# A change to a kernel

A Trainium2 kernel in raw Bass. Each change is traced through the code before it is run; then its result is given, and at the end why.

## The inputs

From the reference program:

~~~python
D_MODEL = 1024
BATCH = 1
SEQ = 256
DEPTH = 2
HEAD_DIM = 64
MIX_WIDTH = D_MODEL
MOBA_HEADS = 6
MLSTM_HEADS = 4
SWA_Q_HEADS = 6
SWA_KV_HEADS = 2
MOBA_WIDTH = MOBA_HEADS * HEAD_DIM
MLSTM_WIDTH = MLSTM_HEADS * HEAD_DIM
SWA_Q_WIDTH = SWA_Q_HEADS * HEAD_DIM
SWA_KV_WIDTH = SWA_KV_HEADS * HEAD_DIM
MOBA_BLOCK = 256
MOBA_TOPK = 3
MOBA_Q_CHUNK = 64
MLSTM_CHUNK = 64
CONV_WIDTH = 4
SWA_WINDOW = 128
ROPE_THETA = 10000.0
D_FF = 4 * D_MODEL
NORM_EPS = 1e-6
IN_SPLITS = (MOBA_WIDTH, MOBA_WIDTH, MOBA_WIDTH, SWA_Q_WIDTH, SWA_KV_WIDTH, SWA_KV_WIDTH, 2 * MLSTM_WIDTH, MLSTM_WIDTH, MLSTM_WIDTH, MLSTM_HEADS, MLSTM_HEADS)
IN_WIDTH = sum(IN_SPLITS)
GRID_W = 64
CTX_LEN = 256
N_Q_HEADS = 8
N_KV_HEADS = 2
GQA_GROUP = N_Q_HEADS // N_KV_HEADS
ATTN_WIDTH = N_Q_HEADS * HEAD_DIM
KV_WIDTH = N_KV_HEADS * HEAD_DIM
CONV_GROUPS = 4
CONV_WIDTH_2 = CONV_GROUPS * 64
CONV_K = 3
FOURIER_GROUPS = 4
FOURIER_GROUP_DIM = 64
N_BRANCHES = 3
D_FF_2 = 4 * D_MODEL
Q_BLOCK = 128
def setup_inputs(seed=0):
    out = dict(first_inputs(seed))
    for name, value in second_inputs(seed + 1).items():
        if name != "x":
            out[name + "_2"] = value
    return out
def setup_inputs(seed=0):
    import zlib
    import numpy as np
    out = dict(_drawn_inputs(seed))
    spreads = {}
    factors = {'conv_b': 4.109,
     'igate_b': 41.654,
     'mlstm_norm': 4.577,
     'moba_q_norm': 8.0,
     'moba_k_norm': 8.0,
     'swa_q_norm': 8.0,
     'swa_k_norm': 8.0,
     'swa_sinks': 3.645,
     'ctx_2': 8.0,
     'c_ctx_2': 3.045,
     'b_mod_2': 4.688,
     'g_norm1_2': 4.441,
     'g_norm2_2': 3.526,
     'g_q_2': 8.0,
     'g_k_2': 8.0}
    for name, (base, spread) in spreads.items():
        noise = np.random.default_rng([zlib.crc32(name.encode()), seed]).standard_normal(out[name].shape)
        drawn = base * np.exp(spread * noise) if base else spread * noise
        out[name] = __import__('jax').numpy.asarray(drawn.astype(out[name].dtype))
    for name, factor in factors.items():
        out[name] = (out[name] * factor).astype(out[name].dtype)
    return out
~~~

## The kernel

This version passes the check below. Parts that the changes do not touch are left out, as marked.

~~~python
from contextlib import ExitStack
from itertools import islice
import numpy as np
import concourse.bass as bass
from concourse import mybir
F32 = mybir.dt.float32
F32R = mybir.dt.float32r
ALU = mybir.AluOpType
ACT = mybir.ActivationFunctionType
AX_X = mybir.AxisListType.X
P = 128
D = 1024
KT = D // P
S = 256
NT = S // P
DEPTH = 2
DH = 64
FF = 4 * D
EPS = 1e-6
ISC = DH ** -0.5
MOBA_H, ML_H, SWA_H, SWA_KV = 6, 4, 6, 2
C_MQ, C_MV, C_SQ, C_SV = 0, 2 * MOBA_H * DH, 3 * MOBA_H * DH, 3 * MOBA_H * DH + (SWA_H + SWA_KV) * DH
# ... lines 23 to 29 left out
ZW = Z_GATE + 2 * ML_H
# ... lines 31 to 35 left out
RAW_N, HL_N = 6, 4
CW = 2048
LOG = 264
SW = 8 * LOG
SPLIT_LEAD = 3
# ... lines 41 to 47 stand in the diff
GATE_EVACS = (3, 3, 4, 6, 7, 8)
UC2 = 19
N_F, N_Q, N_K, N_V = 0, 256, 768, 896
M_SH, M_SC, M_GT = (0, 24), (8, 32), (16, 40)
# ... lines 52 to 67 left out
        self.c_in = self.m_in.next
        self.m_o = Slot(self.c_in + 11, 4)
        self.c_o = self.m_o.next
        self.c_mlp = self.c_o + 4
# ... lines 72 to 75 left out
class Pass:
    def __init__(self, p):
        self.p, self.layer, self.stream = p, (0, 0, 1)[p], (1, 0, 0)[p]
        mini = p == 2
        self.mini = mini
# ... lines 81 to 83 left out
        self.c_in = self.m_in.next
        self.m_o = Slot(self.c_in + 12, 2 if mini else 3, 2)
        self.c_o = self.c_in + 23 + self.m_o.n
        self.c_mlp = self.c_o + 4
        self.m_mlp = Slot(self.c_mlp + 1, not mini)
# ... lines 89 to 95 stand in the diff
        self.mlp = DEPTH + p
        self.qk = p + mini
        self.att = 16 * p
    def ck(self, k):
        return self.c_in + k + min(max(k - MOD_K, 0), self.m_o.n)
# ... lines 101 to 114 left out
NO_SLOT = Slot(0, 0)
MOD_AT = frozenset(m.at(j) for k in LAYERS + PASSES for m in ((k.m_in, k.m_o) if k in LAYERS else (k.m_in, k.m_o, k.m_mlp)) for j in range(m.n))
SPLITS = [c for c in range(PASSES[-1].end) if c not in MOD_AT]
NTH = {c: i for i, c in enumerate(SPLITS)}
# ... lines 119 to 125 left out
K_ID, K_ONE, K_TRI = 0, 128, 256
K_M = 384
# ... lines 128 to 138 left out
    low = np.float32(-1e30)
# ... lines 140 to 147 left out
    rows = np.repeat(np.arange(S // 64, dtype=np.float32)[:, None] * inv2, 64, axis=0)
# ... lines 149 to 167 left out
def build(nc, a, out):
    with ExitStack() as ctx:
        at = [16512]
        def sb(name, shape, dt=F32, where=None):
            size = 4 * int(np.prod(shape[1:]))
            offset = at[0] if where is None else where
            if where is None:
                at[0] += (size + 31) // 32 * 32
            return nc.alloc_sbuf_tensor_at(name, shape, dt, offset=offset)
        def sem(name):
            return ctx.enter_context(nc.semaphore(name))
        at_raw = at[0]
        RAW = sb("RAW", [P, RAW_N, SW])
        HI = sb("HI", [P, HL_N, SW], F32R)
        LO = sb("LO", [P, RAW_N, SW], F32R, at_raw)
        X = sb("X", [P, NT, D])
        at_ah = at[0]
        AHL = sb("AHL", [P, KT, 2, S], F32R)
        AH, AL = AHL[:, :, 0, :], AHL[:, :, 1, :]
        at_yn = at[0]
        YN = sb("YN", [P, NT, D])
        at_z = at[0]
        Z = sb("Z", [P, NT, ZW])
# ... lines 191 to 194 left out
        PM = sb("PM", [P, 2, 512])
        at_pt = at[0]
        PTS = sb("PTS", [P, 2, 512])
        CT = sb("CT", [P, K_W])
        PAR = sb("PAR", [P, 256])
        MOD = sb("MOD", [P, DEPTH, 48, 2])
        MN = sb("MN", [P, DEPTH, ML_H * DH])
        IFB = sb("IFB", [P, DEPTH, 2 * ML_H])
        SK = sb("SK", [P, DEPTH, SWA_H])
# ... lines 204 to 213 left out
        NB = sb("NB", [P, MOBA_H + SWA_H, 2])
        SUM = sb("SUM", [P, MOBA_H + SWA_H, 2])
        SKE = sb("SKE", [P, SWA_H, 2])
        RIN = sb("RIN", [P, MOBA_H + SWA_H, 2])
# ... lines 218 to 224 left out
        DEN = sb("DEN", [P, NT, 4])
        SCL = sb("SCL", [P, DEPTH, 2, KT, 2])
# ... lines 227 to 232 stand in the diff
        XP = sb("XP", [P, 4, S + 3])
        CV = sb("CV", [P, 4, S])
# ... lines 235 to 241 stand in the diff
        ROWS4 = sb("ROWS4", [P, 512], F32, at_scratch + 2048)
        TMP = sb("TMP", [P, 2, 512], F32, at_pm)
        U2 = sb("U2", [P, 2, 512], F32, at_pm)
        RL = sb("RL", [P, 2, 512], F32, at_pt)
        DG = sb("DG", [P, NT, ML_H, P], F32, at_ptm)
# ... lines 247 to 261 left out
        CTX = sb("CTX", [P, NT, D])
# ... lines 263 to 275 left out
        IDM = CT[:, K_ID:K_ID + P]
        ONES = CT[:, K_ONE:K_ONE + P]
        TRI = CT[:, K_TRI:K_TRI + P]
        PS = ctx.enter_context(nc.psum_tensor("PS", [P, 8, 512], F32))
# ... lines 280 to 286 left out
        s_used = sem("chunk_used")
        s_gfree = sem("group_evacuated")
        s_ufree = sem("ubank_evacuated")
# ... lines 290 to 306 left out
        s_src = sem("transpose_source")
        s_tp = sem("transposed")
        s_thi = sem("activation_high")
        s_tlo = sem("activation_low")
# ... lines 311 to 314 left out
        s_qtc = sem("qk_transposed_copied")
        s_s = sem("scores")
        s_sm = sem("scores_masked")
        s_nb = sem("row_max")
        s_e = sem("exp_done")
# ... lines 320 to 328 stand in the diff
        s_ga = sem("gate_abs")
        s_gl = sem("gate_log")
# ... lines 331 to 343 left out
        s_h = sem("mlstm_h")
# ... lines 345 to 467 left out
                    lambda k: MOD[:, q.layer, M_SH[n] + k, stream:stream + 1])
        def pair_of(k):
# ... lines 470 to 475 stand in the diff
            sp.dma_start(X[:, :, :], a["x"][0].rearrange("(t p) d -> p t d", p=P)).then_inc(s_xin, 16)
            def const(dst, src):
                sp.dma_start(dst, src).then_inc(s_cst, 16)
            sp.dma_start(IFB[:, :, 0:4], a["igate_b"].partition_broadcast(P)).then_inc(s_ifb, 16)
            sp.dma_start(IFB[:, :, 4:8], a["fgate_b"].partition_broadcast(P)).then_inc(s_ifb, 16)
# ... lines 481 to 494 left out
            def rows(dst, src):
                sp.dma_start(dst, src.partition_broadcast(P)).then_inc(s_row, 16)
                n_row[0] += 1
            def parameter_rows():
                sp.dma_start(CT[:, K_M:K_W], a["constants"][:, K_M:K_W]).then_inc(s_row, 16)
# ... lines 500 to 505 left out
            for l in range(DEPTH):
                for k, (src, kt, n) in enumerate(chunks1(l)):
                    c = LAYERS[l].m_in.c + k
                    load(c, src, kt, n)
                    if c == 2:
# ... lines 511 to 517 stand in the diff
                for k, (src, kt, n) in enumerate(chunks2(q)):
                    c = q.c - q.mini + k
                    load(c, src, kt, n)
            sp.wait_ge(s_out, 32)
        @block.gpsimd
        def _(pool):
# ... lines 524 to 548 left out
        def _(act):
            def cast(dst, src):
                return nc.scalar.copy(dst, src)
            chain = [0]
            def link(ins):
                chain[0] += 1
                ins.then_inc(s_av, 1)
                act.wait_ge(s_av, chain[0])
# ... lines 557 to 590 left out
            def high(n, scale=None, shift=None, steps=range(4)):
                for s in steps:
                    act.wait_ge(s_tp, n + s - steps[0] + 1)
                    dst = AH[:, 2 * s:2 * s + 2, :]
                    if scale is None:
                        cast(dst, PS[:, norm_bank(n, s), :].rearrange("p (a n) -> p a n", a=2)).then_inc(s_thi, 1)
                        continue
                    whole = vector_scales(s, shift)
                    out = dst if whole else TMP[:, s % 2, :].rearrange("p (a n) -> p a n", a=2)
                    for j in range(2):
                        last = nc.scalar.activation(out[:, j, :],
                                                    PS[:, norm_bank(n, s), 256 * j:256 * j + 256], ACT.Identity,
                                                    scale=scale(2 * s + j),
                                                    bias=0.0 if shift is None else shift(2 * s + j))
                    if whole:
                        last.then_inc(s_thi, 1)
                    else:
                        link(last)
                        cast(dst, out).then_inc(s_thi, 1)
# ... lines 610 to 624 left out
            def mlp(q, c, u, late=NO_SLOT):
                e = EARLY.get(q)
                for i in range(4):
                    for j in range(8):
# ... lines 629 to 645 left out
                        if j < 4:
                            if wide(i, j):
                                act.wait_ge(s_ufree, u + 4 * i + j + 1 + 2)
                                up = U2[:, j % 2, :]
                            else:
                                act.wait_ge(s_used, c + 8 * i + j + late.n + 1 + HL_N)
# ... lines 652 to 655 left out
                                                 RL[:, j % 2, :], ACT.Square).then_inc(s_hh, 1)
                        if i == 0 and j == 0:
# ... lines 658 to 664 stand in the diff
                else:
                    sum_squares(X, g0 + 2, L.m_in)
# ... lines 667 to 680 left out
                for k in range(8):
# ... lines 682 to 685 left out
                    if k in (1, 2):
# ... lines 687 to 690 left out
                        for q in (2 * j, 2 * j + 1):
                            tap, bias = 92 + 16 * l + q, 112 + 4 * l + q
                            last = nc.scalar.activation(CV[:, q, :], PS[:, 4 + j, 256 * (q % 2):256 * (q % 2) + 256],
                                                        ACT.Identity, scale=PAR[:, tap:tap + 1],
                                                        bias=PAR[:, bias:bias + 1])
# ... lines 696 to 706 left out
                    if k == 6:
# ... lines 708 to 710 left out
                        nc.scalar.activation(ME[:, :, :, :], ME[:, :, :, :], ACT.Exp).then_inc(s_mex, 1)
                        act.wait_ge(s_mem, l + 1)
                        nc.scalar.activation(GT2[:, :, :], GT2[:, :, :], ACT.Exp, scale=-1.0).then_inc(s_exm, 1)
                    if k == 7:
                        copy_group(1, c0 + k, Z[:, :, 768:1280], 512)
                def turned(j):
                    w = 512 if j < 5 else 256
                    act.wait_ge(s_qt, 6 * l + j + 1)
                    cast(QKT[:, 2 * j:2 * j + w // 256, :].rearrange("p a n -> p (a n)"),
                         PS[:, QT_BANK[j], 0:w]).then_inc(s_qtc, 1)
                def weights_turned(j):
                    act.wait_ge(s_mt, 3 * l + j + 1)
                    cast(PTM[:, j, :, :].rearrange("p a n -> p (a n)"), PS[:, 3, :]).then_inc(s_mtc, 1)
# ... lines 724 to 740 stand in the diff
                turned(0)
                turned(1)
# ... lines 743 to 745 left out
                copy_group(0, c0 + 9, Z[:, :, 1280:1792], 512)
                exps(1)
                weights_turned(1)
                act.wait_ge(s_gfree, g0 + 7)
                nc.scalar.activation(QK[:, :, 12:NQK, :].rearrange("p t h d -> p t (h d)"),
# ... lines 751 to 764 stand in the diff
                for j in range(3, 6):
                    turned(j)
# ... lines 767 to 792 stand in the diff
                act.wait_ge(s_qt2, j + 1)
                cast(KTB[:, :, S * ctx:S * ctx + S],
                     PS[:, bank, :].rearrange("p (a n) -> p a n", a=2)).then_inc(s_qc2, 1)
            def gate_diagonals(q, n, dg):
                act.wait_ge(s_modc, 12 * q.layer + 6 * n + 6)
                for k in range(8):
                    last = nc.scalar.activation(dg[:, k, :], IDM, ACT.Identity,
                                                scale=MOD[:, q.layer, M_GT[n] + k, q.stream:q.stream + 1])
                last.then_inc(s_dgb, 1)
            def gate_rows(n, banks, factor):
                act.wait_ge(s_gt, n + 1)
                for j in range(2):
                    last = nc.scalar.activation(GTB[:, 512 * j:512 * j + 512], PS[:, banks[j], :], ACT.Identity,
                                                scale=factor)
# ... lines 807 to 966 left out
            for half in range(2):
                act.wait_ge(s_gfree, LP.g + GR2 - 1 + half + 2)
# ... lines 969 to 972 left out
        def _(dve):
            chain = [0]
            def link(ins):
                chain[0] += 1
# ... lines 977 to 983 stand in the diff
                dve.wait_ge(s_hi, NTH[c] + 1)
                n = chunk_words(c)
                tt(LO[:, c % RAW_N, 0:n], RAW[:, c % RAW_N, 0:n], HI[:, NTH[c] % HL_N, 0:n].bitcast(F32),
                   ALU.subtract).then_inc(s_lo, 1)
# ... lines 988 to 990 left out
            def norm(n, m, src):
                dve.wait_ge(s_ss, n + 1)
                stt(MS[:, 0:2], SSQ[:, 0, :], EPS, SSQ[:, 1, :], ALU.add, ALU.add).then_inc(s_ms, 1)
# ... lines 994 to 997 left out
            def low(n, scale=None, shift=None, steps=range(4)):
                for s in steps:
                    d = 2 * s
                    hi = AH[:, d:d + 2, :].bitcast(F32)
                    lo = AL[:, d:d + 2, :]
                    dve.wait_ge(s_thi, n + s - steps[0] + 1)
                    full = PS[:, norm_bank(n, s), :] if scale is None else TMP[:, s % 2, :]
                    full = full.rearrange("p (a n) -> p a n", a=2)
                    if scale is not None and shift is not None and vector_scales(s, shift):
                        for j in range(2):
                            last = ts(TMP[:, s % 2, 256 * j:256 * j + 256], PS[:, norm_bank(n, s), 256 * j:256 * j + 256],
                                      scale(d + j), shift(d + j), ALU.mult, ALU.add)
                        link(last)
                    if scale is not None and shift is None:
                        for j in range(2):
                            last = stt(lo[:, j, :], PS[:, norm_bank(n, s), 256 * j:256 * j + 256], scale(d + j), hi[:, j, :],
                                       ALU.mult, ALU.subtract)
                        last.then_inc(s_tlo, 1)
                    else:
                        tt(lo, full, hi, ALU.subtract).then_inc(s_tlo, 1)
# ... lines 1018 to 1063 left out
            def mlp(q, c, u, m, later=None):
                e = EARLY.get(q)
                for i in range(4):
                    for j in range(8):
# ... lines 1068 to 1083 left out
                        if j < 4:
# ... lines 1085 to 1094 left out
                            tt(HIDL[:, j // 2, cols:cols + 2, :].rearrange("p a n -> p (a n)"),
                               U2[:, j % 2, :], hid.bitcast(F32), ALU.subtract).then_inc(s_hl, 1)
# ... lines 1097 to 1105 left out
            split(0)
            low(0, lambda k: PAR[:, k:k + 1])
            for c in range(1, SPLIT_LEAD):
# ... lines 1109 to 1115 stand in the diff
                    spare(L.m_in, 1)
                    low(4 * t0, lambda k: PAR[:, 8 * l + k:8 * l + k + 1])
                    spare(L.m_in, 2, 3)
                runs = ((0, 12, Z[:, :, 0:768], ((0, 6), (6, 12))),
                        (12, NQK, Z[:, :, C_SQ:C_SV], ((12, 18), (18, 20))))
                def parts(r):
                    h1, h2, z, gains = runs[r]
                    return QK[:, :, h1:h2, :], z.rearrange("p t (h d) -> p t h d", d=DH), h2 - h1, gains
                def first_squares():
# ... lines 1125 to 1127 left out
                    ts(MS[:, 32:48], MS[:, 32:48], 1.0 / DH, EPS, ALU.mult, ALU.add).then_inc(s_msa, 1)
                def qk_squares(r):
                    q, z, n, _ = parts(r)
# ... lines 1131 to 1236 left out
                def weigh():
                    dve.wait_ge(s_mex, l + 1)
                    dve.wait_ge(s_ms3, l + 1)
                    for j in range(3):
                        for b in range(2):
                            m = ME[:, j, b:ML_H:2, :]
                            col = 256 * (j % 2)
# ... lines 1244 to 1264 stand in the diff
                            ts(NB[:, h, :], MX[:, h % 2, :], -ISC, None, ALU.mult).then_inc(s_nb, 1)
                        else:
                            ts(NB[:, h, :], MX[:, h % 2, :], -ISC, NSK[:, l, h - 6:h - 5], ALU.mult,
                               ALU.min).then_inc(s_nb, 1)
                def probabilities(pair):
                    if 6 * l + pair:
                        dve.wait_ge(s_o, 6 * l + pair + 1)
                    for h in (2 * pair, 2 * pair + 1):
                        dve.wait_ge(s_pt, h0 + h + 1 + 2)
                        nc.vector.tensor_copy(PTS[:, h % 2, 0:384], PS[:, 6 + h % 2, 0:384]).then_inc(s_pe, 1)
# ... lines 1275 to 1289 stand in the diff
                o = PS[:, 0:2, 0:260].rearrange("p t (h d) -> p t h d", h=ML_H)
                link(nc.vector.tensor_copy(DEN[:, :, :], o[:, :, :, DH]))
                link(stt(GT1[:, :, :], DEN[:, :, :], -1.0, DEN[:, :, :], ALU.mult, ALU.max))
                link(tt(DEN[:, :, :], GT1[:, :, :], GT2[:, :, :], ALU.max))
                link(nc.vector.reciprocal(DEN[:, :, :], DEN[:, :, :]))
                link(tt(hm, o[:, :, :, 0:DH], DEN[:, :, :].unsqueeze(3).to_broadcast((P, NT, ML_H, DH)),
                        ALU.mult))
# ... lines 1297 to 1332 stand in the diff
                gain = lambda k: PAR[:, 16 + 8 * l + k:17 + 8 * l + k]
                ahead(L.c_o)
# ... lines 1335 to 1344 stand in the diff
            norm_scales(0, 1)
            dve.wait_ge(s_pad, 1)
            def head_squares(q, n, h1):
# ... lines 1348 to 1351 left out
                ts(MS[:, 0:w], MS[:, 0:w], 1.0 / DH, EPS, ALU.mult, ALU.add).then_inc(s_ms, 1)
# ... lines 1353 to 1543 left out
        def _(pe):
# ... lines 1545 to 1552 left out
            def transposes(source, n, src, steps=range(4), m=NO_SLOT, bank=2, first=0, free=0, idle=()):
                if m.here:
                    if free:
                        pe.wait_ge(s_gfree, free)
                    for j in range(3):
                        mod_chunk(m, j, bank)
                if idle:
                    idle_products(*idle[0])
                pe.wait_ge(s_src, source + 1)
                for s in range(len(steps)):
                    if m.here and s == 2:
                        mod_chunk(m, 3, bank)
                        if idle:
                            idle_products(*idle[1])
                    if n:
                        pe.wait_ge(s_tlo, n + s + 1)
                    for k in range(2):
                        for t in range(NT):
                            col = 128 * (2 * (s + first) + k)
                            last = nc.tensor.transpose(PS[:, norm_bank(n, s + first), 256 * k + 128 * t:256 * k + 128 * t + 128],
                                                       src[:, t, col:col + 128], IDM)
                    last.then_inc(s_tp, 1)
                return n
            def residual_turned(free, n, steps):
                pe.wait_ge(s_gfree, free)
                for s in steps:
                    pe.wait_ge(s_tlo, n + s + 1)
                    for k in range(2):
                        for t in range(NT):
                            col = 128 * (2 * s + k)
                            last = nc.tensor.transpose(PS[:, 6 + s % 2, 256 * k + 128 * t:256 * k + 128 * t + 128],
                                                       X[:, t, col:col + 128], IDM)
                    last.then_inc(s_tp, 1)
# ... lines 1586 to 1588 left out
            def arrived(c):
                pe.wait_ge(s_lo, NTH[c] + 1)
            def slot(c, kt, n):
                hi = HI[:, NTH[c] % HL_N, 0:kt * n].rearrange("p (a n) -> p a n", a=kt)
                lo = LO[:, c % RAW_N, 0:kt * n].rearrange("p (a n) -> p a n", a=kt)
                return hi, lo
# ... lines 1595 to 1666 left out
            def half_group(c, pair, h, n=512, ts=None):
                tokens_out(c, 2 * pair, 4, n, AH[:, 4 * h:4 * h + 4, :], AL[:, 4 * h:4 * h + 4, :], h == 0, h == 1,
                           ts, 4 * h)
# ... lines 1670 to 1688 left out
            def mlp(q, c, u, m, ts, free=None, tiles=None):
# ... lines 1690 to 1692 left out
                for i in range(4):
                    for j in range(2 if free and i == 0 else 0, 4):
                        pe.wait_ge(s_ufree, u + 4 * i + j + 1)
                        first = i == 0 and j == 0
# ... lines 1697 to 1705 left out
                    if i == 0 and q >= DEPTH:
                        pe.wait_ge(s_gtc, 2 * (q - DEPTH) + 2)
                    for j in range(4):
# ... lines 1709 to 1712 left out
                        if e and i == 3 and j == 0:
                            pe.wait_ge(s_ufree, u + 4 * i + 2 + 1 + 2)
                        if e and i == 3 and j < 3:
# ... lines 1716 to 1722 stand in the diff
                tokens_out(c0, 0, KT, LOG, AH, AL, True, True, ts)
                for j in range(2):
                    pe.wait_ge(s_ufree, u0 + j + 1)
                    features_out(c0 + 1 + j, 4 + j, AH, AL)
# ... lines 1727 to 1752 left out
                def scores(pair):
                    pe.wait_ge(s_sm, h0 + 2 * pair + 2)
                    for t in range(NT):
                        for h in (2 * pair, 2 * pair + 1):
                            r = 64 * (h % 2)
                            if h < MOBA_H:
                                q, k = QKT[r:r + 64, h // 2, :], QKT[r:r + 64, 3 + h // 2, :]
                            else:
                                kv = (h - 6) // 3
                                q = QKT[r:r + 64, 6 + (h - 6) // 2, :]
                                k = QKT[r:r + 64, 9 if kv == h % 2 else 10, :]
                            if t == 0:
                                mm(PS[:, 4 + h % 2, 0:128], q[:, 0:128], k[:, 0:128], start=True, stop=True)
                            else:
                                mm(PS[:, 4 + h % 2, 128:384], q[:, 128:256], k, start=True,
# ... lines 1768 to 1790 stand in the diff
                half_group(c0 + 4, 1, 1)
                pe.wait_ge(s_gfree, g0 + 3)
                tokens_out(c0 + 5, 0, KT, 256, AH, AL, True, True)
                pe.wait_ge(s_gfree, g0 + 4)
                half_group(c0 + 6, 1, 0)
                half_group(c0 + 7, 1, 1)
                pe.wait_ge(s_gfree, g0 + 5)
                half_tile(c0 + 8, 0, 0, 0)
                pe.wait_ge(s_lqk, l + 1)
                pe.wait_ge(s_ufree, u0 + 2 + 2)
                for j, (t, s) in enumerate(((0, 0), (1, 0), (1, 1))):
                    for h in range(ML_H):
                        r = 64 * (h % 2)
                        col = 256 * (j % 2) + 128 * (h // 2)
# ... lines 1805 to 1820 left out
                pe.wait_ge(s_qtc, 6 * l + 3 + 2)
# ... lines 1822 to 1824 left out
                pe.wait_ge(s_gfree, g0 + 7)
# ... lines 1826 to 1830 left out
                tokens_out(c0 + 10, 0, KT, 256, AH, AL, True, True, tiles=(1,))
                turn(2)
# ... lines 1833 to 1840 stand in the diff
                    o0, o1 = PS[:, 0, 65 * n:65 * n + 65], PS[:, 1, 65 * n:65 * n + 65]
                    mm(o0, PTM[:, 0, n, :], V65[:, 0, n, :], start=True, stop=True)
                    mm(o1, PTM[:, 1, n, :], V65[:, 0, n, :], start=True, stop=False)
                    last = mm(o1, PTM[:, 2, n, :], V65[:, 1, n, :], start=False, stop=True)
# ... lines 1845 to 1847 left out
                pe.wait_ge(s_pe, h0 + 6 + 2)
                turn_qk(3)
                turn_qk(4)
                pe.wait_ge(s_qtc, 6 * l + 4 + 2)
                turn_qk(5)
                pe.wait_ge(s_qtc, 6 * l + 6 + 2)
# ... lines 1854 to 1885 stand in the diff
                    for k in range(2):
                        for t in range(NT):
# ... lines 1888 to 1898 left out
            def merge_tile(q, t, n):
# ... lines 1900 to 1902 left out
                hi, lo = slot(c, kt, D if b < 2 else 512)
# ... lines 1904 to 1911 left out
                for j in range(kt):
                    th, tl = (w[:, 2 * b + j, 128 * t:128 * t + 128] for w in (AH, AL))
# ... lines 1914 to 1918 left out
            def output_tile(q, t, half, h):
                c = q.c_o + 2 * half + h
                arrived(c)
                hi, lo = slot(c, 4, 512)
# ... lines 1923 to 2115 left out
~~~

## The check

Each version is built for the chip and then run in the instruction-level simulator with its race detector on. The run must end, and the outputs must be finite and agree with the reference within bounds. A version can fail by a data race, a semaphore race, a deadlock, NaN or inf, wrong values, a read of memory that it has not written, or a refusal by the build. The simulator fills memory that was never written with NaN and refuses most reads of bytes that still belong to an earlier tile.

## Change 1, to the kernel above

~~~diff
--- before.py
+++ after.py
@@ -41,7 +41,7 @@
 N1 = 11 + 4 + 32
 GR1 = 10
 UC1 = 18
-SRC1 = 4
+SRC1 = 3
 GR2 = 11
 MOD_K = 11
 MERGE_BANK = (0, 1, 3, 4)
@@ -89,7 +89,7 @@
         self.end = self.c_mlp + 32 + self.m_mlp.n
         self.g = GR1 * DEPTH + GR2 * p + mini
         self.u = UC1 * DEPTH + UC2 * p
-        self.t = 12 * DEPTH + 4 * p + 4 * mini
+        self.t = 8 * DEPTH + 4 * p + 4 * mini
         self.src = SRC1 * DEPTH + p + mini
         self.norm = 2 * DEPTH + p + mini
         self.pow = 5 * DEPTH + 4 * p + 2 * mini
@@ -227,6 +227,7 @@
         NM2 = sb("NM2", [P, QH, 2])
         SM2 = sb("SM2", [P, QH, 2])
         RN2 = sb("RN2", [P, QH, 2])
+        PMB = sb("PMB", [P, 2, 384])
         at_scratch = at[0]
         QK = sb("QK", [P, NT, NSL, DH])
         HM = sb("HM", [P, NT, ML_H * DH], F32, at_scratch)
@@ -235,7 +236,7 @@
         ME = sb("ME", [P, 3, ML_H, P])
         at_ptm = at[0]
         PTM = sb("PTM", [P, 3, ML_H, P])
-        V65 = sb("V65", [P, NT, ML_H, DH + 1], F32, at_ah)
+        V65 = sb("V65", [P, NT, ML_H, DH + 1], F32, at_yn + 4 * (MOBA_H + ML_H) * DH)
         PR0 = sb("PR0", [P, P], F32, at_z)
         PR1 = sb("PR1", [P, P], F32, at_z + 512)
         ROWS = sb("ROWS", [P, 512], F32, at_yn)
@@ -320,9 +321,14 @@
         s_pt = sem("probs_transposed")
         s_pe = sem("probs_copied")
         s_o = sem("head_output")
-        s_oe = sem("head_output_copied")
-        s_ske = sem("sink_in")
-        s_sko = sem("sink_exp")
+        s_ok = sem("first_heads_kept")
+        s_oh = sem("head_output_high")
+        s_oe = sem("head_output_split")
+        s_ri = sem("sink_sums_inverted")
+        s_ps = sem("probs_scaled")
+        s_ht = sem("mlstm_h_turned")
+        s_hth = sem("mlstm_h_high")
+        s_htl = sem("mlstm_h_low")
         s_cv = sem("conv_done")
         s_sg = sem("conv_sigmoid")
         s_lqk = sem("mlstm_qk")
@@ -470,6 +476,12 @@
             return 2 * (k - 11)
         def head_tile(v):
             return 2 * (v // 4) + v % 2, v % 4 // 2
+        def probs(h):
+            return PM[:, h % 2, 0:384] if h // 2 % 2 == 0 else PMB[:, h % 2, :]
+        def turned_heads(pair):
+            b = pair if pair < MOBA_H // 2 else pair + ML_H // 2
+            out = PS[:, 2, S * (pair % 2):S * (pair % 2) + S]
+            return out, out if pair else YN[:, 1, 640:896], AH[:, b, :], AL[:, b, :]
         block = ctx.enter_context(nc.Block())
         @block.sync
         def _(sp):
@@ -511,7 +523,7 @@
                         parameter_rows()
                         assert n_row[0] + 1 == N_ROWS
                     if c == LAYERS[-1].c_mlp:
-                        sp.wait_ge(s_src, SRC1 * l + 3)
+                        sp.wait_ge(s_oe, 6 * l + 6 + 2)
                         sp.wait_ge(s_mcol, LAYERS[l].m_o.set + 1)
                         sp.dma_start(CTX[:, :, :], a["ctx_2"][0].rearrange("(t p) d -> p t d", p=P)).then_inc(s_ctx, 16)
             for q in PASSES:
@@ -658,7 +670,7 @@
                             rows_out(late, 0)
             for l in range(DEPTH):
                 L = LAYERS[l]
-                c0, g0, u0, t0, h0 = L.c_in, GR1 * l, UC1 * l, 3 * l, 12 * l
+                c0, g0, u0, t0, h0 = L.c_in, GR1 * l, UC1 * l, 2 * l, 12 * l
                 if l == 0:
                     act.wait_ge(s_xin, 16)
                     sum_squares(X, tiles=(0,))
@@ -724,17 +736,34 @@
                 def exps(pair):
                     for h in (2 * pair, 2 * pair + 1):
                         act.wait_ge(s_nb, h0 + h + 1)
-                        nc.scalar.activation(PM[:, h % 2, 0:128], PM[:, h % 2, 0:128], ACT.Exp, scale=ISC,
+                        if h >= MOBA_H:
+                            nc.scalar.activation(SKE[:, h - 6, :], NB[:, h, :], ACT.Exp, bias=SK[:, l, h - 6:h - 5])
+                        pm = probs(h)
+                        nc.scalar.activation(pm[:, 0:128], pm[:, 0:128], ACT.Exp, scale=ISC,
                                              bias=NB[:, h, 0:1], accum_out=SUM[:, h, 0:1])
-                        nc.scalar.activation(PM[:, h % 2, 128:384], PM[:, h % 2, 128:384], ACT.Exp, scale=ISC,
+                        nc.scalar.activation(pm[:, 128:384], pm[:, 128:384], ACT.Exp, scale=ISC,
                                              bias=NB[:, h, 1:2], accum_out=SUM[:, h, 1:2]).then_inc(s_e, 1)
-                def heads_out(pair):
-                    act.wait_ge(s_o, 6 * l + pair + 1 + 1)
-                    col = 2 * DH * pair if pair < MOBA_H // 2 else 2 * DH * pair + DH * ML_H
-                    for j in range(2):
-                        last = cast(YN[:, :, col + DH * j:col + DH * j + DH],
-                                    PS[:, 2, 128 * j:128 * j + 128].rearrange("p (t d) -> p t d", t=2))
-                    last.then_inc(s_oe, 1)
+                def scaled(pair):
+                    act.wait_ge(s_ri, 3 * l + pair - 2)
+                    for h in (2 * pair, 2 * pair + 1):
+                        pm = probs(h)
+                        nc.scalar.activation(pm[:, 0:128], pm[:, 0:128], ACT.Identity, scale=RIN[:, h, 0:1])
+                        nc.scalar.activation(pm[:, 128:384], pm[:, 128:384], ACT.Identity,
+                                             scale=RIN[:, h, 1:2]).then_inc(s_ps, 1)
+                def heads_high(pair):
+                    if pair:
+                        act.wait_ge(s_o, 6 * l + pair + 1 + 1)
+                    else:
+                        act.wait_ge(s_ok, l + 1)
+                    _, out, hi, _ = turned_heads(pair)
+                    cast(hi, out).then_inc(s_oh, 1)
+                def first_heads_kept():
+                    act.wait_ge(s_o, 6 * l + 1 + 1)
+                    out, kept, _, _ = turned_heads(0)
+                    cast(kept, out).then_inc(s_ok, 1)
+                def mlstm_high():
+                    act.wait_ge(s_ht, l + 1)
+                    cast(AH[:, 3:5, :], PS[:, 5, :].rearrange("p (a n) -> p a n", a=2)).then_inc(s_hth, 1)
                 def rows_kept():
                     act.wait_ge(s_used, L.m_o.at(L.m_o.n - 1) + 1 + HL_N)
                     cast(ROWS4[:, :], PS[:, 3, :]).then_inc(s_mrow, 1)
@@ -751,14 +780,15 @@
                                      Z[:, :, C_SQ:C_SV], ACT.Square).then_inc(s_sq, 1)
                 exps(2)
                 weights_turned(2)
-                heads_out(0)
-                heads_out(1)
+                first_heads_kept()
                 copy_group(0, c0 + 10, Z[:, :, Z_LV:Z_LO], 256)
+                heads_high(0)
+                heads_high(1)
                 act.wait_ge(s_gfree, g0 + 8)
                 cast(V65[:, :, :, DH:DH + 1], ONES[:, 0:NT * ML_H].rearrange("p (t h d) -> p t h d", t=NT, d=1))
                 cast(V65[:, :, :, 0:DH],
                      Z[:, :, Z_LV:Z_LO].rearrange("p t (h d) -> p t h d", h=ML_H)).then_inc(s_v65, 1)
-                heads_out(2)
+                heads_high(2)
                 act.wait_ge(s_qk, 2 * l + 2)
                 cast(QK[:, :, NQK, :], QK[:, :, NQK - 1, :])
                 cast(QK[:, :, NQK + 1, :], QK[:, :, NQK - 2, :]).then_inc(s_qsw, 1)
@@ -767,26 +797,27 @@
                 exps(3)
                 act.wait_ge(s_h, l + 1)
                 nc.scalar.activation(CV[:, 0:2, :], HM[:, :, :], ACT.Square).then_inc(s_hsq, 1)
+                scaled(3)
                 exps(4)
                 split(L.c_o)
-                heads_out(3)
+                scaled(4)
+                heads_high(3)
                 exps(5)
-                act.wait_ge(s_ske, l + 1)
-                nc.scalar.activation(SKE[:, :, :], SKE[:, :, :], ACT.Exp).then_inc(s_sko, 1)
+                scaled(5)
                 split(L.c_o + 1)
-                heads_out(4)
+                heads_high(4)
+                mlstm_high()
                 rows_kept()
-                heads_out(5)
-                high(4 * t0 + 4)
+                heads_high(5)
                 split(L.c_o + 2)
                 for k in range(3):
                     ahead(L.c_o + k)
                 gain = lambda k: PAR[:, 16 + 8 * l + k:17 + 8 * l + k]
                 act.wait_ge(s_used, L.c_o + 2 + 1 + HL_N)
-                high(4 * t0 + 8, gain, steps=(0, 1))
+                high(4 * t0 + 4, gain, steps=(0, 1))
                 ahead(L.c_o + 3)
                 act.wait_ge(s_used, L.c_o + 3 + 1 + HL_N)
-                high(4 * t0 + 10, gain, steps=(2, 3))
+                high(4 * t0 + 6, gain, steps=(2, 3))
                 sum_squares(X, junk=QKT)
                 mlp(l, L.c_mlp, u0 + 2)
             def keys_out(qk, j, ctx, bank):
@@ -977,7 +1008,7 @@
                 ins.then_inc(s_dv, 1)
                 dve.wait_ge(s_dv, chain[0])
             tt, ts, stt = nc.vector.tensor_tensor, nc.vector.tensor_scalar, nc.vector.scalar_tensor_tensor
-            for s, n in ((s_used, HL_N), (s_gfree, 2), (s_ufree, 2), (s_tlo, 2), (s_qtc, 2), (s_sm, 2), (s_pt, 2), (s_pe, 2), (s_o, 1), (s_oe, 1),
+            for s, n in ((s_used, HL_N), (s_gfree, 2), (s_ufree, 2), (s_tlo, 2), (s_qtc, 2), (s_sm, 2), (s_pt, 2), (s_pe, 2), (s_o, 1), (s_oe, 2),
                          (s_qc2, 2), (s_x2, 2), (s_t2, 2), (s_p2, 2), (s_o2, 1), (s_oe2, 1)):
                 dve.sem_inc(s, n)
             def split(c):
@@ -1109,7 +1140,7 @@
                 split(c)
             for l in range(DEPTH):
                 L = LAYERS[l]
-                c0, g0, u0, t0, h0 = L.c_in, GR1 * l, UC1 * l, 3 * l, 12 * l
+                c0, g0, u0, t0, h0 = L.c_in, GR1 * l, UC1 * l, 2 * l, 12 * l
                 if l:
                     spare(L.m_in, 0)
                     norm(2 * l, 5 * l, X)
@@ -1244,21 +1275,33 @@
                             last = stt(m, PS[:, 4 + 2 * (j // 2) + b, col:col + 256].rearrange("p (h n) -> p h n", h=2),
                                        ISC, m, ALU.mult, ALU.mult)
                     last.then_inc(s_mp, 1)
-                def invert(h1, n):
-                    link(nc.vector.reciprocal(RIN[:, h1:h1 + n, :], SUM[:, h1:h1 + n, :]))
-                def divide(h1, n):
-                    col = DH * h1 if h1 < MOBA_H else DH * (h1 + ML_H)
-                    y = YN[:, :, col:col + n * DH].rearrange("p t (h d) -> p t h d", h=n)
-                    return tt(y, y, RIN[:, h1:h1 + n, :].rearrange("p h t -> p t h").unsqueeze(3)
-                              .to_broadcast((P, NT, n, DH)), ALU.mult)
+                def scaled(pair):
+                    h = 2 * pair
+                    dve.wait_ge(s_e, h0 + h + 2)
+                    link(nc.vector.reciprocal(RIN[:, h:h + 2, :], SUM[:, h:h + 2, :]))
+                    for h in (2 * pair, 2 * pair + 1):
+                        pm = probs(h)
+                        ts(pm[:, 0:128], pm[:, 0:128], RIN[:, h, 0:1], None, ALU.mult)
+                        ts(pm[:, 128:384], pm[:, 128:384], RIN[:, h, 1:2], None, ALU.mult).then_inc(s_ps, 1)
+                def inverted(pair):
+                    h = 2 * pair
+                    dve.wait_ge(s_e, h0 + h + 2)
+                    link(tt(SUM[:, h:h + 2, :], SUM[:, h:h + 2, :], SKE[:, h - 6:h - 4, :], ALU.add))
+                    nc.vector.reciprocal(RIN[:, h:h + 2, :], SUM[:, h:h + 2, :]).then_inc(s_ri, 1)
+                def heads_low(pair):
+                    dve.wait_ge(s_oh, 6 * l + pair + 1)
+                    _, out, hi, lo = turned_heads(pair)
+                    tt(lo, out, hi.bitcast(F32), ALU.subtract).then_inc(s_oe, 1)
                 def maxima(pair):
                     for h in (2 * pair, 2 * pair + 1):
                         dve.wait_ge(s_s, h0 + h + 1)
-                        dve.wait_ge(s_pt, h0 + h + 1)
+                        if h0 + h > 1:
+                            dve.wait_ge(s_pt, h0 + h - 1)
+                        pm = probs(h)
                         old = CT[:, K_M:K_M + 256] if h < MOBA_H else CT[:, K_M + 256:K_M + 512]
-                        nc.vector.tensor_tensor_reduce(PM[:, h % 2, 0:128], PS[:, 4 + h % 2, 0:128], caus, 1.0, -3e38,
+                        nc.vector.tensor_tensor_reduce(pm[:, 0:128], PS[:, 4 + h % 2, 0:128], caus, 1.0, -3e38,
                                                        ALU.add, ALU.max, MX[:, h % 2, 0:1])
-                        nc.vector.tensor_tensor_reduce(PM[:, h % 2, 128:384], PS[:, 4 + h % 2, 128:384], old, 1.0, -3e38,
+                        nc.vector.tensor_tensor_reduce(pm[:, 128:384], PS[:, 4 + h % 2, 128:384], old, 1.0, -3e38,
                                                        ALU.add, ALU.max, MX[:, h % 2, 1:2]).then_inc(s_sm, 1)
                         dve.wait_ge(s_sm, h0 + h + 1 + 2)
                         if h < MOBA_H:
@@ -1275,15 +1318,21 @@
                 weigh()
                 ahead(c0 + 7)
                 maxima(0)
+                scaled(0)
                 maxima(1)
                 probabilities(0)
+                scaled(1)
                 qk_squares(1)
                 maxima(2)
                 probabilities(1)
+                scaled(2)
                 qk_norm(1)
                 probabilities(2)
+                heads_low(0)
+                heads_low(1)
                 qk_sin(1)
                 qk_cos(1)
+                heads_low(2)
                 hm = HM[:, :, :].rearrange("p t (h d) -> p t h d", h=ML_H)
                 dve.wait_ge(s_exm, l + 1)
                 dve.wait_ge(s_mo, l + 1)
@@ -1297,36 +1346,31 @@
                 dve.wait_ge(s_so, l + 1)
                 tt(HM[:, :, :], HM[:, :, :], Z[:, :, Z_LO:Z_GATE], ALU.mult).then_inc(s_h, 1)
                 maxima(3)
-                dve.wait_ge(s_oe, 6 * l + 3 + 1)
-                invert(0, 6)
-                divide(0, 6)
+                maxima(4)
+                inverted(3)
                 probabilities(3)
-                maxima(4)
+                maxima(5)
+                inverted(4)
                 dve.wait_ge(s_hsq, l + 1)
                 link(nc.vector.tensor_reduce(MS[:, 0:8].rearrange("p (t h) -> p t h", t=NT),
                                              CV[:, 0:2, :].rearrange("p t (h d) -> p t h d", h=ML_H), AX_X,
                                              ALU.add))
                 ts(MS[:, 0:8], MS[:, 0:8], 1.0 / DH, EPS, ALU.mult, ALU.add).then_inc(s_ms, 1)
                 probabilities(4)
-                maxima(5)
+                heads_low(3)
+                inverted(5)
                 dve.wait_ge(s_rs, 5 * l + 4)
                 link(tt(hm, hm, RS[:, 0:8].rearrange("p (t h) -> p t h", t=NT).unsqueeze(3)
                         .to_broadcast((P, NT, ML_H, DH)), ALU.mult))
                 tt(YN[:, :, MOBA_H * DH:(MOBA_H + ML_H) * DH], HM[:, :, :],
                    MN[:, l:l + 1, :].to_broadcast((P, NT, ML_H * DH)), ALU.mult).then_inc(s_src, 1)
-                tt(SKE[:, :, :], NB[:, 6:12, :], SK[:, l, :].unsqueeze(2).to_broadcast((P, 6, 2)),
-                   ALU.add).then_inc(s_ske, 1)
                 split(L.c_o)
                 probabilities(5)
-                dve.wait_ge(s_e, h0 + 12)
-                dve.wait_ge(s_sko, l + 1)
-                link(tt(SUM[:, 6:12, :], SUM[:, 6:12, :], SKE[:, :, :], ALU.add))
-                invert(6, 6)
-                dve.wait_ge(s_oe, 6 * l + 5 + 1)
-                divide(6, 4)
-                dve.wait_ge(s_oe, 6 * l + 6 + 1)
-                divide(10, 2).then_inc(s_src, 1)
-                low(4 * t0 + 4)
+                heads_low(4)
+                dve.wait_ge(s_hth, l + 1)
+                tt(AL[:, 3:5, :], PS[:, 5, :].rearrange("p (a n) -> p a n", a=2), AH[:, 3:5, :].bitcast(F32),
+                   ALU.subtract).then_inc(s_htl, 1)
+                heads_low(5)
                 split(L.c_o + 1)
                 split(L.c_o + 2)
                 mod_out(L.m_o, TAIL_BANK)
@@ -1335,10 +1379,10 @@
                 add_group(L.c_o + 1, 0)
                 ahead(L.c_o + 1)
                 ahead(L.c_o + 2)
-                low(4 * t0 + 8, gain, steps=(0, 1))
+                low(4 * t0 + 4, gain, steps=(0, 1))
                 add_group(L.c_o + 3, 1)
                 ahead(L.c_o + 3)
-                low(4 * t0 + 10, gain, steps=(2, 3))
+                low(4 * t0 + 6, gain, steps=(2, 3))
                 mlp(l, L.c_mlp, u0 + 2, NO_SLOT, (2 * l + 1, 5 * l + 4))
                 for half in range(2):
                     add_group(L.c_mlp + 30 + half, half, var=VAR)
@@ -1716,7 +1760,7 @@
                             transposes(e.src, e.t + j + (j > 0), YN, ((0, 1), (2,), (3,))[j], first=j + (j > 0))
             for l in range(DEPTH):
                 L = LAYERS[l]
-                c0, g0, u0, t0, h0 = L.c_in, GR1 * l, UC1 * l, 3 * l, 12 * l
+                c0, g0, u0, t0, h0 = L.c_in, GR1 * l, UC1 * l, 2 * l, 12 * l
                 pe.wait_ge(s_ufree, u0 + 2)
                 pe.wait_ge(s_gfree, g0 + 2)
                 ts = transposes(SRC1 * l, 4 * t0, YN, m=L.m_in, bank=2)
@@ -1768,23 +1812,46 @@
                                    stop=True).then_inc(s_s, 1)
                 def turn(pair):
                     for h in (2 * pair, 2 * pair + 1):
-                        pe.wait_ge(s_e, h0 + h + 1)
+                        pe.wait_ge(s_ps, h0 + h + 1)
                         pe.wait_ge(s_pe, h0 + h + 1)
                         for j in range(3):
                             last = nc.tensor.transpose(PS[:, 6 + h % 2, 128 * j:128 * j + 128],
-                                                       PM[:, h % 2, 128 * j:128 * j + 128], IDM)
+                                                       probs(h)[:, 128 * j:128 * j + 128], IDM)
                         last.then_inc(s_pt, 1)
                 def values(pair):
-                    pe.wait_ge(s_oe, 6 * l + pair + 1)
-                    for h in (2 * pair, 2 * pair + 1):
-                        col = C_MV + DH * h if h < MOBA_H else C_SV + DH * ((h - 6) // 3)
-                        v = Z[:, :, col:col + DH]
-                        pe.wait_ge(s_pe, h0 + h + 1 + 2)
-                        p, o = PTS[:, h % 2, :], PS[:, 2, 128 * (h % 2):128 * (h % 2) + 128]
-                        mm(o[:, 0:64], p[:, 0:128], v[:, 0, :], start=True, stop=True)
-                        mm(o[:, 64:128], p[:, 128:256], v[:, 0, :], start=True, stop=False)
-                        last = mm(o[:, 64:128], p[:, 256:384], v[:, 1, :], start=False, stop=True)
+                    if pair == 1:
+                        pe.wait_ge(s_ok, l + 1)
+                    else:
+                        pe.wait_ge(s_oe, 6 * l + pair + 2)
+                    pe.wait_ge(s_pe, h0 + 2 * pair + 2 + 2)
+                    out = turned_heads(pair)[0]
+                    for t in range(NT):
+                        for h in (2 * pair, 2 * pair + 1):
+                            col = C_MV + DH * h if h < MOBA_H else C_SV + DH * ((h - 6) // 3)
+                            o = out[DH * (h % 2):DH * (h % 2) + DH, 128 * t:S]
+                            last = mm(o, Z[:, t, col:col + DH], PTS[:, h % 2, 256 * t:256 + 128 * t], start=t == 0,
+                                      stop=t == 1)
                     last.then_inc(s_o, 1)
+                def out_part(c, pair, js, rows=0, first=False, done=False):
+                    hi, lo = slot(c, 4, 512)
+                    for t in range(NT):
+                        o = PS[:, 2 * pair + t, :]
+                        for j in js:
+                            th, tl = (w[:, rows + j, 128 * t:128 * t + 128] for w in (AH, AL))
+                            mm(o, th, hi[:, j, :], start=first and j == js[0], stop=False)
+                            mm(o, th, lo[:, j, :], start=False, stop=False)
+                            last = mm(o, tl, hi[:, j, :], start=False, stop=done and rows > 0 and j == js[-1])
+                    if done:
+                        last.then_inc(s_used, 1)
+                def turn_mlstm():
+                    pe.wait_ge(s_src, SRC1 * l + 2)
+                    pe.wait_ge(s_sm, h0 + 12 + 2)
+                    for k in range(2):
+                        for t in range(NT):
+                            col = 128 * (MOBA_H // 2 + k)
+                            last = nc.tensor.transpose(PS[:, 5, 256 * k + 128 * t:256 * k + 128 * t + 128],
+                                                       YN[:, t, col:col + 128], IDM)
+                    last.then_inc(s_ht, 1)
                 def modulation(j):
                     mod_chunk(L.m_o, j, 3)
                 half_group(c0 + 3, 1, 0)
@@ -1833,8 +1900,8 @@
                 values(1)
                 pe.wait_ge(s_mtc, 3 * l + 3)
                 modulation(0)
+                modulation(1)
                 values(2)
-                modulation(1)
                 pe.wait_ge(s_v65, l + 1)
                 pe.wait_ge(s_gfree, g0 + 8)
                 for n in range(ML_H):
@@ -1854,32 +1921,35 @@
                 scores(3)
                 modulation(2)
                 modulation(3)
+                scores(4)
                 turn(3)
-                scores(4)
                 modulation(4)
+                scores(5)
                 values(3)
                 turn(4)
-                scores(5)
                 modulation(5)
+                modulation(6)
                 values(4)
-                modulation(6)
                 turn(5)
                 modulation(7)
+                arrived(L.c_o)
+                pe.wait_ge(s_h, l + 1)
+                pe.wait_ge(s_oe, 6 * l + 3 + 2)
+                out_part(L.c_o, 0, (0, 1, 2), first=True)
+                turn_mlstm()
                 values(5)
-                pe.wait_ge(s_pe, h0 + 12 + 2)
-                transposes(SRC1 * l + 1, 4 * t0 + 4, YN, (0, 1))
-                transposes(SRC1 * l + 2, 4 * t0 + 6, YN, (2, 3), first=2)
-                ts = 4 * t0 + 4
-                pe.wait_ge(s_h, l + 1)
-                half_group(L.c_o, 0, 0, ts=ts)
                 mod_columns(L.m_o, TAIL_BANK, ROWS4)
-                half_group(L.c_o + 1, 0, 1, ts=ts)
-                pe.wait_ge(s_oe, 6 * l + 6 + 1)
+                pe.wait_ge(s_htl, l + 1)
+                out_part(L.c_o, 0, (3,), done=True)
+                arrived(L.c_o + 1)
+                out_part(L.c_o + 1, 0, (0,), rows=4)
+                pe.wait_ge(s_oe, 6 * l + 6 + 2)
+                out_part(L.c_o + 1, 0, (1, 2, 3), rows=4, done=True)
                 pe.wait_ge(s_modc, L.m_o.g + 4)
                 half_group(L.c_o + 2, 1, 0)
-                residual_turned(g0 + 9, 4 * t0 + 8, (0, 1))
+                residual_turned(g0 + 9, 4 * t0 + 4, (0, 1))
                 half_group(L.c_o + 3, 1, 1)
-                mlp(l, L.c_mlp, u0 + 2, NO_SLOT, 4 * t0 + 8, g0 + 10)
+                mlp(l, L.c_mlp, u0 + 2, NO_SLOT, 4 * t0 + 4, g0 + 10)
             def turn_heads(n, steps):
                 for j, (h, bank) in enumerate(steps):
                     pe.wait_ge(s_qc2, n + (2 if len(steps) == 1 else j + 1 if j < 2 else 2))
~~~

### Trace

1. Inventory, in diff order.
- SRC1 4→3 and Pass.t 12→8 per layer: counts on s_src, s_tp, s_thi, s_tlo.
- PMB, new SBUF, 2·384·4 = 3072 bytes. V65 moves from at_ah to at_yn + 2560.
- Semaphores: s_ske, s_sko go; s_ok, s_oh, s_ri, s_ps, s_ht, s_hth, s_htl come.
- New helpers probs(h) and turned_heads(pair).
- SP: the CTX load waits s_oe 6l+8.
- ACT: exps also makes SKE; scaled, heads_high, first_heads_kept, mlstm_high are new; the y `high` goes.
- DVE: s_oe starts at 2; scaled, inverted, heads_low are new; the divides and the y `low` go.
- PE: turn waits s_ps; values writes transposed heads to bank 2; out_part (banks 0, 1) and turn_mlstm (bank 5) are new; order changes.

2. Do the counts still balance? Per layer the y transposes and their high/low went (4 steps), so 12→8; the residual moves from 4·t0+8 to 4·t0+4 in ACT, DVE and PE alike. One s_src increment, on `divide(10, 2)`, is removed, so 4→3. turn_mlstm waits 3l+2, the mlstm product after the norm. norm_bank(n, s) is not printed; whether it depends on n beyond n = 0 cannot be seen. The counts agree.

3. Does V65 now collide inside YN? V65 is 2·4·65 = 520 floats at float 640, so 640..1159. The kept pair is YN[:, 1, 640:896] = 1664..1919. The mlstm output YN[:, :, 384:640] is 384..639 and 1408..1663. All are disjoint. The norm's YN was read by transposes long before ACT writes V65. Other overlays on at_yn among the omitted lines are unseen; ROWS ends at float 512.

4. Probability buffers. Heads 0,1 use PM, 2,3 PMB, 4,5 PM, up to 10,11 PMB; layer 1 begins on PM, last used by heads 8,9. maxima waits s_pt ≥ h0+h−1 with a start of 2, so h0+h−3 heads are transposed. Head 4 needs 1 (head 0); head 11 needs 8 (head 7); global head 12 needs 9 (head 8). Exactly the four-back owner each time. PMB is first written by maxima(1), before exps(1) reads it.

5. Are scaled operands ordered? Pairs 0..2: DVE waits s_e h0+h+2, links the reciprocal, then scales in place and increments s_ps. Pairs 3..5: exps writes SKE before the exponentials, and inverted waits s_e, links SUM+SKE, and increments s_ri; ACT waits 3l+pair−2 = 3l+1..3l+3. SKE = exp(NB+SK) equals the old expression. SK on ACT is a new reader; NB for h ≥ 6 is a min with NSK, and ACT waits s_nb first, so the order depends on NSK's making, which is not printed but takes SK as its only plausible source.

6. s_ps is incremented by two engines: can a count be met by the wrong one? ACT's pair 3 follows s_ri from inverted(3), which follows maxima(3), which waits on scores(3), issued by PE after turn(2) had waited s_ps h0+6. So DVE's six increments precede ACT's. The next layer's DVE increments come after heads_low(5), downstream of ACT's scaled(5). That rules out a mixed count.

7. values. For pair 0, PTS columns 0:256 hold key tile 0 for both query tiles, 256:384 key tile 1 for query tile 1. `256 * t:256 + 128 * t` gives 0:256 and 256:384; `128 * t:S` gives outputs 0:256 and 128:256. Start is on t = 0. Even heads write partitions 0–63, odd 64–127; the Trainium skill's PSUM page clears has_written per bank and quadrant written, so the odd head's start leaves the even head's bits. The other half's group in bank 2 is already finished.

8. Bank 2 collisions. values(1) waits s_ok, so pair 0's PSUM read is over; pair 0 is later read from YN. values(2) waits s_oe 6l+4, start 2, so heads_low(0) and (1) are done; values(5) waits 6l+7, five done. No PE write meets an ACT or DVE read of an earlier pair.

9. Is AH overwritten while projections read it? heads_high(0) follows `copy_group(0, c0 + 10, ...)`, whose chunk is the last that reads AH; copy_group's body is omitted, but it takes data that chunk produces. heads_low writes AL only after s_oh. Blocks b are 0,1,2 and 5,6,7, with 3,4 from mlstm: the column order of the old YN.

10. Deadlock, first half. DVE scaled(0) needs exps(0), maxima(0) only. scaled(1) precedes probabilities(1), which needs turn(1). probabilities(2) needs values(1), which needs s_ok: ACT reaches first_heads_kept after exps(2) and weights_turned(2). values(2) needs heads_low(1), placed right after probabilities(2); heads_high(1) needs values(1) only. DVE's qk_sin and qk_cos do not hold values(2).

11. Second half. PE: scores(4), turn(3), scores(5), values(3), turn(4), values(4), turn(5). turn(3) needs inverted(3), after maxima(4), which needs scores(4): issued first. inverted(4) follows maxima(5), which needs scores(5) and turn(3): both before turn(4). values(4) needs heads_low(3), from ACT heads_high(3) after scaled(4). inverted(5) needs exps(5), after heads_high(3), after values(3). turn(5) follows. heads_low(4) needs heads_high(4), after values(4). values(5) needs that and probabilities(5). mlstm_high waits turn_mlstm, issued before values(5), while heads_high(5) comes after. No cycle.

12. out_part and bank 5. Banks 0, 1 held the mlstm result; PE waits s_h, after DVE's reads. Start is only on the first product of c_o; (3,) and rows = 4 accumulate. s_used rises once each for c_o and c_o+1, in order after the m_o chunks. turn_mlstm waits s_sm h0+14, twelve maxima, so bank 5 is not being read; s_htl precedes PE's later use.

13. mod_columns now precedes the s_htl wait and may overlap reads of banks 2 and 5. Before, the y transposes ordered it after all head copies. TAIL_BANK is not printed; were it 2 or 5, ACT's heads_high(5) or DVE's read of bank 5 before s_htl would collide. PE's `s_modc` wait before half_group on banks 2, 3 would fit bank 3, whose rows rows_kept has emptied. This stays open, without a printed line for a fault.

14. CTX: heads_low(5) comes after all PE value products and DVE's reads, so s_oe 6l+8 stands for the old s_src point. The SBUF total cannot be formed.

15. Weighing. No printed line yields a race, cycle or wrong value. The riskiest access is bank 2 reused by values, closed by `pe.wait_ge(s_oe, 6 * l + pair + 2)`; the residual doubt is TAIL_BANK, norm_bank and space. The forecast is that the version passes.

Verdict before the run: it passes the check (chance of passing: 75 in 100).

### Result

The version passed the check. It also gave the right result on a Trainium2 chip.

## Why change 1 passed

A near version failed with a data race:

~~~text
PsumBankConflict: PSUM bank conflict (core 0): PE WRITE(PS) and the earlier Activation READ(PS) both use PSUM bank 2, partitions 0-31, and nothing orders them: the earlier instruction is Activation instruction #75 and engine PE is only synchronized with Activation instructions through #71.
Prior Instruction I-983 : ACT TensorCopy wait:S[head_output]>=2 out=[dt.float32r@AHL_53_set:[[4096, 128], [1, 256]]] in=[dt.float32@PS_set+1024:[[4096, 128], [1, 256]]]  update:S[head_output_high]++1
[cut]
~~~

From that version to this one (the hunks that bear on the fault; 4 others are left out):

~~~diff
--- before.py
+++ after.py
@@ -480,5 +481,6 @@
         def turned_heads(pair):
             b = pair if pair < MOBA_H // 2 else pair + ML_H // 2
-            return PS[:, 2, S * (pair % 2):S * (pair % 2) + S], AH[:, b, :], AL[:, b, :]
+            out = PS[:, 2, S * (pair % 2):S * (pair % 2) + S]
+            return out, out if pair else YN[:, 1, 640:896], AH[:, b, :], AL[:, b, :]
         block = ctx.enter_context(nc.Block())
         @block.sync
@@ -750,7 +752,14 @@
                                              scale=RIN[:, h, 1:2]).then_inc(s_ps, 1)
                 def heads_high(pair):
-                    act.wait_ge(s_o, 6 * l + pair + 1 + 1)
-                    out, hi, _ = turned_heads(pair)
+                    if pair:
+                        act.wait_ge(s_o, 6 * l + pair + 1 + 1)
+                    else:
+                        act.wait_ge(s_ok, l + 1)
+                    _, out, hi, _ = turned_heads(pair)
                     cast(hi, out).then_inc(s_oh, 1)
+                def first_heads_kept():
+                    act.wait_ge(s_o, 6 * l + 1 + 1)
+                    out, kept, _, _ = turned_heads(0)
+                    cast(kept, out).then_inc(s_ok, 1)
                 def mlstm_high():
                     act.wait_ge(s_ht, l + 1)
@@ -772,4 +781,5 @@
                 exps(2)
                 weights_turned(2)
+                first_heads_kept()
                 copy_group(0, c0 + 10, Z[:, :, Z_LV:Z_LO], 256)
                 heads_high(0)
@@ -1810,5 +1820,8 @@
                         last.then_inc(s_pt, 1)
                 def values(pair):
-                    pe.wait_ge(s_oe, 6 * l + pair + 1)
+                    if pair == 1:
+                        pe.wait_ge(s_ok, l + 1)
+                    else:
+                        pe.wait_ge(s_oe, 6 * l + pair + 2)
                     pe.wait_ge(s_pe, h0 + 2 * pair + 2 + 2)
                     out = turned_heads(pair)[0]
~~~

The easiest place to break is PSUM bank 2. `turned_heads` gives successive pairs alternate halves of that one bank, so separate columns look like separate buffers. The Trainium skill's PSUM page says otherwise: two engines on one bank and quadrant collide even at disjoint columns.

In the near version `values` waited only for `6 * l + pair + 1`. s_oe starts at 2, so in layer 0 `values(1)` (target 2) passed with no head split. The message names an ACT read at PS+1024, 256 wide, waiting head_output>=2: `heads_high(0)`, reading columns 0:256 of bank 2. The PE write is cut off; likely it is `values(1)` writing columns 256:512.

Here `first_heads_kept` copies pair 0 from bank 2 into `YN[:, 1, 640:896]` and increments s_ok. `values(1)` has `pe.wait_ge(s_ok, l + 1)`, and both `heads_high(0)` and `heads_low(0)` then read YN. Every other pair waits `6 * l + pair + 2`: `values(2)` needs 4, so two heads_low calls, and `values(5)` in layer 0 needs 7, so five. Each heads_low follows its heads_high through s_oh, so both readers have left the bank before PE writes it again.

The trace in hindsight. Step 8 decided it, by the real cause; step 15 then names only the s_oe wait, though pair 1 is held by s_ok.

Step 10 is false in "heads_low(1), placed right after probabilities(2)": `heads_low(0)` stands between. Step 12 is false in "Start is only on the first product of c_o": `out_part` loops over t, so there are two starts, one in bank 0 and one in bank 1. Neither changes the outcome.

Step 5 guessed how NSK is made; steps 2, 9 and 13 leaned on left-out norm_bank, copy_group and TAIL_BANK. The pass shows that the check, build and simulator together, found no conflict or space failure there; it does not show TAIL_BANK's value.

To carry over. When a change puts successive results in two halves of one PSUM bank, check that the PE's wait for each write covers every other engine's read of the whole bank, counting the semaphore's starting value, not just the reads of the half being reused.
